# A change to a kernel

A Trainium2 kernel in Tile for eight cores. Each change is traced through the code before it is run; then its result is given, and at the end why.

## The inputs

From the reference program:

~~~python
D_MODEL = 1024
BATCH = 1
SEQ = 256
DEPTH = 2
CHUNK = 64
EPS = 1e-6
HG_HEADS = 4
HG_DK = 128
HG_DV = 128
HG_WIDTH = HG_HEADS * HG_DV
SW_HEADS = 8
KV_HEADS = 2
GROUP = SW_HEADS // KV_HEADS
HEAD_DIM = 64
SW_WIDTH = SW_HEADS * HEAD_DIM
KV_WIDTH = KV_HEADS * HEAD_DIM
WINDOW = 128
W_CHUNKS = WINDOW // CHUNK
IN_WIDTH = 4 * HG_WIDTH + SW_WIDTH + 2 * KV_WIDTH + 2 * D_MODEL
D_FF = 3584
N_EXPERTS = 8
TOP_K = 2
N_DENSE = (DEPTH + 1) // 2
N_MOE = DEPTH // 2
PLE_DIM = 256
kernel_name = "hybrid_hgrn2_swa_moe_trunk"
_drawn_inputs = setup_float32
def setup_float32(seed: int = 0) -> dict:
    key = jax.random.key(0)
    ks = jax.random.split(key, 24)
    f32 = jnp.float32
    def nrm(k, shape, fan_in):
        return jax.random.normal(k, shape, f32) * fan_in ** -0.5
    def gain(k, shape):
        return 1.0 + 0.02 * jax.random.normal(k, shape, f32)
    return {
        "x": jax.random.normal(ks[0], (BATCH, SEQ, D_MODEL), f32),
        "p": jax.random.normal(ks[1], (DEPTH, BATCH, SEQ, PLE_DIM), f32),
        "lb_logits": jax.random.normal(ks[2], (DEPTH, HG_WIDTH), f32),
        "g_mix": gain(ks[3], (DEPTH, D_MODEL)),
        "w_in": nrm(ks[4], (DEPTH, D_MODEL, IN_WIDTH), D_MODEL),
        "q_norm": gain(ks[5], (DEPTH, HEAD_DIM)),
        "k_norm": gain(ks[6], (DEPTH, HEAD_DIM)),
        "sinks": 0.5 * jax.random.normal(ks[7], (DEPTH, SW_HEADS), f32),
        "hgrn_norm": gain(ks[8], (DEPTH, HG_WIDTH)),
        "w_pa": nrm(ks[9], (DEPTH, HG_WIDTH, D_MODEL), HG_WIDTH),
        "w_pb": nrm(ks[10], (DEPTH, SW_WIDTH, D_MODEL), SW_WIDTH),
        "w_o": nrm(ks[11], (DEPTH, D_MODEL, D_MODEL), D_MODEL),
        "g_ffn": gain(ks[12], (DEPTH, D_MODEL)),
        "w_dense_gate": nrm(ks[13], (N_DENSE, D_MODEL, D_FF), D_MODEL),
        "w_dense_up": nrm(ks[14], (N_DENSE, D_MODEL, D_FF), D_MODEL),
        "w_dense_down": nrm(ks[15], (N_DENSE, D_FF, D_MODEL), D_FF),
        "w_router": nrm(ks[16], (N_MOE, D_MODEL, N_EXPERTS), D_MODEL),
        "w_moe_gate": nrm(ks[17], (N_MOE, N_EXPERTS, D_MODEL, D_FF), D_MODEL),
        "w_moe_up": nrm(ks[18], (N_MOE, N_EXPERTS, D_MODEL, D_FF), D_MODEL),
        "w_moe_down": nrm(ks[19], (N_MOE, N_EXPERTS, D_FF, D_MODEL), D_FF),
        "g_ple": gain(ks[20], (DEPTH, D_MODEL)),
        "w_ple_gate": nrm(ks[21], (DEPTH, D_MODEL, D_MODEL), D_MODEL),
        "w_ple_up": nrm(ks[22], (DEPTH, PLE_DIM, D_MODEL), PLE_DIM),
    }
def setup_float32(seed=0):
    import zlib
    import numpy as np
    out = dict(_drawn_inputs(seed))
    spreads = {}
    factors = {'q_norm': 6.389, 'k_norm': 3.697, 'sinks': 8.0, 'g_ple': 8.0}
    for name, (base, spread) in spreads.items():
        noise = np.random.default_rng([zlib.crc32(name.encode()), seed]).standard_normal(out[name].shape)
        drawn = base * np.exp(spread * noise) if base else spread * noise
        out[name] = __import__('jax').numpy.asarray(drawn.astype(out[name].dtype))
    for name, factor in factors.items():
        out[name] = (out[name] * factor).astype(out[name].dtype)
    return out
def setup_inputs():
    return {k: jnp.asarray(v).astype(jnp.bfloat16) for k, v in setup_float32(0).items()}
~~~

## The kernel

This version passes the check below. Parts that the changes do not touch are left out, as marked.

~~~python
from concourse import mybir
import concourse.bass as bass
A = mybir.AluOpType
AF = mybir.ActivationFunctionType
AX = mybir.AxisListType
BF = mybir.dt.bfloat16
F16 = mybir.dt.float16
F32 = mybir.dt.float32
G8 = [list(range(8))]
ALL = ("core_a", "core_b", "hbm")
HEAD = ("core_a", "core_b")
EPS = 1e-6
CAP = 88
MORE = (256 - CAP + 1) // 2
RING = 27
DEPTH_Q = 6
NSEM = 20
def input_shard_spec():
    return {
        "lb_logits": (None, HEAD),
        "sinks": (None, ALL),
        "hgrn_norm": (None, HEAD),
# ... lines 23 to 37 left out
def kernel(tc, ins, outs):
    nc = tc.nc
    V, S, P, T, Y = nc.vector, nc.scalar, nc.gpsimd, nc.tensor, nc.sync
# ... lines 41 to 45 left out
    with ExitStack() as es:
# ... lines 47 to 51 left out
        tmp = es.enter_context(tc.sbuf_pool(name="tmp", bufs=1))
        psp = es.enter_context(tc.psum_pool(name="psp", bufs=8))
        def ps(dt=F32):
            return psp.tile([128, 512 if dt == F32 else 1024], dt, tag="ps", name="ps")
# ... lines 56 to 58 left out
        SYNC = mybir.DependencyInfo(mybir.DependencyClass.Sync, mybir.DependencyReason.DATA)
        def ins_of(i):
            return getattr(i, "ins", i)
        def load(out, in_):
            inst = ins_of(Y.dma_start(out=out, in_=in_))
            if hold[0] is not None:
                tc.add_manual_dep(inst, hold[0].name, SYNC, reason="gate")
            elif len(paced) >= DEPTH_Q:
                tc.add_manual_dep(inst, paced[-DEPTH_Q].name, SYNC, reason="pace")
            paced.append(inst)
            return inst
        def later(t, fn):
            pending.append((t, fn))
        small = []
        def stream(gate, us, extra=0):
            hold[0] = ins_of(gate)
            for _ in range(extra):
                small.pop(0)()
            while pending and us > 0:
                t, fn = pending.pop(0)
                fn()
                us -= t
        NOSYNC = mybir.DependencyInfo(mybir.DependencyClass.NoSync, mybir.DependencyReason.DATA)
        bank_last = {}
        def after(i, prev):
            tc.add_manual_dep(ins_of(i), ins_of(prev).name, NOSYNC, reason="order")
            return i
        def in_bank_order(out, i):
            prev = bank_last.get(out.tensor.name)
            if prev is not None:
                after(i, prev)
            bank_last[out.tensor.name] = i
            return i
        def mm(out, lhsT, rhs, start, stop):
            return in_bank_order(out, T.matmul(out, lhsT, rhs, start=start, stop=stop))
        def tr(out, in_, ident):
            return in_bank_order(out, T.transpose(out, in_, ident))
        def chunk():
            return ring.tile([128, 2048], BF, tag="ring", name="ring")
        pbuf = cst.tile([128, 2048], F16, name="pbuf")
        xt = act.tile([128, 28 * CAP], BF, tag="ma", name="xt")[:, 0:2048].rearrange("p (t f) -> p t f", t=2)
        Y.dma_start(out=xt[:, 0, :], in_=ins["x"][0, 0:128, :])
        Y.dma_start(out=xt[:, 1, :], in_=ins["x"][0, 128:256, :])
        misc = cst.tile([128, 512], F16, name="misc")
        grow = cst.tile([16, 128], BF, name="grow")
        S.dma_start(out=grow[:], in_=ins["g_mix"][:, :].rearrange("l (k f) -> (l k) f", f=128))
        grow2 = cst.tile([8, 128], BF, name="grow2")
        crev, tri, ones16, id16 = (misc[:, i * 128:(i + 1) * 128] for i in range(4))
# ... lines 107 to 110 left out
        idf = cst.tile([128, 128], F32, name="idf")
        idb = cst.tile([128, 128], BF, name="idb")
        idbi = V.tensor_copy(idb[:], id16)
        onesb = cst.tile([128, 1], BF, name="onesb")
        V.memset(onesb[:], 1.0)
        mhalf = cst.tile([128, 4], F32, name="mhalf")
        V.memset(mhalf[:], -0.5)
        halves = cst.tile([128, 2], F32, name="halves")
        V.memset(halves[:, 0:1], 0.0)
        V.memset(halves[:, 1:2], 1.0)
        epsc = cst.tile([128, 1], F32, name="epsc")
        V.memset(epsc[:], EPS)
        wz = cst.tile([128, 512], F16, name="wz")
        V.memset(wz[:], 0.0)
        dummy = cst.tile([128, 1], F32, name="dummy")
        S.activation(dummy[:], epsc[:], AF.Softplus)
        flag = cst.tile([128, 1], F32, name="flag")
        V.tensor_copy(flag[:], halves[:, bass.ds(half, 1)])
        row = cst.tile([1, 2, 256], BF, name="row")
        snr = cst.tile([1, 2], BF, name="snr")
        onerow = cst.tile([1, 128], BF, name="onerow")
        V.memset(onerow[:], 1.0)
        onerf = cst.tile([1, 128], F32, name="onerf")
        V.memset(onerf[:], 1.0)
        W = [dict(), dict()]
        def load_win(l, between=None, between2=None):
            w = ins["w_in"][l].rearrange("(k p) f -> p k f", p=128)
            d = W[l]
            def sec(nm, width):
                c = chunk()
                d["_" + nm] = c[:, 0:8 * width].rearrange("p (k f) -> p k f", k=8)
                d[nm] = c[:].rearrange("p (k s f) -> p k s f", k=8, s=2) if width == 256 else d["_" + nm]
            def put(nm, a, b, reg, off):
                load(d["_" + nm][:, :, a:b], w[:, :, bass.ds(reg + off, b - a)])
            r = [lambda: (sec("fi", 256), put("fi", 0, 128, head * 128, 512)),
# ... lines 146 to 158 left out
        def load_small(l):
            d = W[l]
            pap = ins["w_pa"][l].rearrange("(k p) f -> p k f", p=128)
            pbp = ins["w_pb"][l].rearrange("(k p) f -> p k f", p=64)
            wop = ins["w_o"][l].rearrange("(p k) f -> p k f", p=128)
            def new(nm, n):
                d[nm] = wsm.tile([128, n, 128], BF, tag=nm, name=f"{nm}{l}")
            return [lambda: (new("pa", 4), load(d["pa"][:], pap)),
                    lambda: (new("pb", 8), load(d["pb"][0:64], pbp)),
                    lambda: (new("wo", 8), load(d["wo"][:], wop))]
        def load_ple(l):
            d = W[l]
            def new(nm, shape):
                d[nm] = wsm.tile([128] + shape, BF, tag=nm, name=f"{nm}{l}")
            return [lambda: (new("p", [2, 256]), load(d["p"][:], ins["p"][l, 0].rearrange("(t p) f -> p t f", p=128))),
                    lambda: (new("pu", [2, 128]), load(d["pu"][:], ins["w_ple_up"][l].rearrange("(p k) f -> p k f", p=128))),
                    lambda: (new("pg", [8, 128]), load(d["pg"][:], ins["w_ple_gate"][l].rearrange("(p k) f -> p k f", p=128)))]
        cmat = cst.tile([128, 1024], F16, name="cmat")
        mask = cst.tile([128, 1024], F16, name="mask")
        wr_b = cst.tile([128, 8], BF, name="wr_b")
        halft = cst.tile([128, 128], F16, name="halft")
        V.memset(halft[:], 0.5)
        V.memset(mask[:], 0.0)
        def half_of(t, lv, side):
            n, h = 1 << lv, 64 >> lv
            return t.rearrange("p (n s j) -> p s j n", n=n, s=2)[:, side]
        def select(out, in_, lv, sn, sj, base, cm):
            n, h = 1 << lv, 64 >> lv
            pat = [p for p in ([sj, h], [sn, n]) if p[1] > 1] if (h > 1 or n > 1) else [[0, 1]]
            if h == 1:
                out, in_ = out[:, 0, :], in_[:, 0, :]
            if n == 1:
                out, in_ = out[:, :, 0], in_[:, :, 0]
            return P.affine_select(out=out, in_=in_, pattern=pat, compare_op=A.is_ge, fill=0.0, base=base, channel_multiplier=cm)
        def decay_consts(lv):
            h = 64 >> lv
            cl = cmat[:, lv * 128:(lv + 1) * 128]
            select(half_of(cl, lv, 1), half_of(tri, lv, 1), lv, -2 * h, 0, -h, 1)
            select(half_of(cl, lv, 0), half_of(crev, lv, 0), lv, 2 * h, 0, h - 1, -1)
        def mask_consts(lv, prev):
            h = 64 >> lv
            u = half_of(mask[:, lv * 128:(lv + 1) * 128], lv, 1)
            after(select(u, half_of(halft[:], lv, 1), lv, -2 * h, 0, 0, 1), prev)
            select(u, u, lv, 2 * h, 0, h - 1, -1)
# ... lines 203 to 205 left out
        def tiny_loads(prev):
            def pq(out, in_):
                return after(P.dma_start(out=out, in_=in_), prev)
            for nm, s in (("q_norm", 0), ("k_norm", 1)):
                pq(row[0:1, 0, :].rearrange("o (l s d) -> o l s d", l=2, s=2)[:, :, s, :], ins[nm][:, :].unsqueeze(0))
            pq(snr[:], ins["sinks"][:, :].rearrange("l o -> o l"))
            for i, nm in enumerate(("g_ffn", "g_ple", "hgrn_norm", "lb_logits")):
                i = pq(grow2[2 * i:2 * i + 2, :], ins[nm][:, :])
            for lv in range(4):
                mask_consts(lv, i)
        def tiny_loads2(prev):
            for lv in range(4, 7):
                mask_consts(lv, prev)
            i = after(P.tensor_scalar(mask[:, 896:1024], id16, 0.5, None, A.mult), prev)
            after(P.dma_start(out=wr_b[:], in_=ins["w_router"][0]), i)
            after(P.dma_start(out=row[0:1, 1, :].rearrange("o (l f) -> o l f", l=2), in_=ins["lb_logits"][:, :].unsqueeze(0)), i)
# ... lines 222 to 226 left out
        fu = [chunk(), chunk()]
        def load_ff(nm, tl, i):
            src = ins[nm][0].rearrange("(k p) f -> p k f", p=128)
            load(tl[i][:, 0:1792].rearrange("p (k f) -> p k f", k=4), src[:, 4 * i:4 * i + 4, :])
        def load_fd(i):
            load(fd[i][0:112, :].rearrange("p (k f) -> p k f", k=2),
                 ins["w_dense_down"][0].rearrange("(k p) f -> p k f", p=112)[:, 2 * i:2 * i + 2, :])
# ... lines 234 to 250 left out
        def moe_chunk(lst, src, kk):
            c = chunk()
            load(c[:].rearrange("p (k f) -> p k f", k=kk), src)
            lst.append(c)
# ... lines 255 to 261 left out
        def last_down():
            c = chunk()
            for i in range(2):
                load(c[:, i * 1024:(i + 1) * 1024], dsrc[:, 26 + i, :])
            md.append(c)
# ... lines 267 to 269 left out
        xb = [cst.tile([128, 2048], F16, name=f"xb{i}") for i in range(3)]
        sgs = [cst.tile([128, 8, 2], F32, name=f"sgs{i}") for i in range(4)]
        sgm = cst.tile([128, 8, 18], F32, name="sgm")
# ... lines 273 to 275 left out
        def next_buf():
            turn[0] += 1
            return xb[(turn[0] - 1) % 3][:].rearrange("p (r f) -> p r f", r=8)
        SPREAD = "R (p k) f -> S (R p) k f"
        def send(out, in_, pat="R p f -> S p R f", a2a=False):
            r = free_sems.pop(0)
            inc = cc.remote_dma_broadcast_einops(out, in_, remote_sem=r, **({"rearrange": pat} if a2a else {"repeat": pat}), **({"sizes": {"k": 8}} if pat == SPREAD else {}))
            cc.wait_inc(r, inc, acquire=[out])
        def keep_warm(dep, n, prev=None):
            wps = ps()
            for _ in range(n):
                i = mm(wps[:], dep, wz[:], start=True, stop=True)
                if prev is not None:
                    after(i, prev)
        keep_warm(wz[:, 0:128], 6)
        gcol = cst.tile([128, 24], F32, name="gcol")
        lnlb = cst.tile([128, 128], F32, name="lnlb")
        qkg = cst.tile([128, 2, 2, 64], F32, name="qkg")
        snk = cst.tile([128, 2], F32, name="snk")
        wr = cst.tile([128, 8], F32, name="wr")
        ssq = act.tile([128, 2], F32, name="ssq0")
        sqk = tmp.tile([128, 1024], F16, tag="Dq", name="sqk", bufs=1)
        for tt in range(2):
            sqi = S.activation(sqk[:], xt[:, tt, :], AF.Square, accum_out=ssq[:, tt:tt + 1])
        pow_last = [None]
        def rstd_of(ssq_ap, n, width, nm):
            r2 = act.tile([128, 4], F32, tag="rt" + nm, name="rt" + nm)
            pow_last[0] = P.tensor_tensor(r2[:, 0:width], ssq_ap, mhalf[:, 0:width], A.pow)
            return ssq_ap, r2
        def token_diag(rt, prev=None):
            dg = tmp.tile([128, 2, 128], F16, tag="dg", name="dg")
            for tt in range(2):
                i = V.tensor_scalar(dg[:, tt, :], id16, rt[:, tt:tt + 1], 32.0, A.mult, A.mult)
                if prev is not None:
                    after(i, prev)
            return dg
        def token_bcast(dg):
            bp = ps()
            mm(bp[:, 0:256], ones16, dg[:].rearrange("p t f -> p (t f)"), start=True, stop=True)
            return bp
        def to_rb(bp, prev=None):
            rb = tmp.tile([128, 256], F32, tag="rb", name="rb")
            i = V.tensor_copy(rb[:], bp[:, 0:256])
            if prev is not None:
                after(i, prev)
            return rb
        gcol2 = cst.tile([128, 8], F32, name="gcol2")
        gfh = cst.tile([128, 2], F32, name="gfh")
        gmix1 = cst.tile([128, 1], F32, name="gmix1")
        kab = cst.tile([128, 2, 2], F32, name="kab")
        ghalf = cst.tile([128, 2], F32, name="ghalf")
        def qk_consts(prev):
            bp2 = ps()
            mm(bp2[:, 0:256], onerow[:], row[0:1, 0, :], start=True, stop=True)
            mm(bp2[:, 256:258], onerow[:], snr[:], start=True, stop=True)
            bv = bp2[:, 0:256].rearrange("p (l s d) -> p l s d", l=2, s=2)
            after(V.tensor_scalar(qkg[:, :, 0, :], bv[:, :, 0, :], 0.125, None, A.mult), prev)
            after(V.tensor_copy(qkg[:, :, 1, :], bv[:, :, 1, :]), prev)
            after(V.tensor_copy(snk[:], bp2[:, 256:258]), prev)
            after(V.tensor_copy(idf[:], id16), prev)
        def gain_consts(prev, pe_prev):
            gps2 = ps(BF)
            after(tr(gps2[:, 0:8], grow2[:, :], idb[0:8, 0:8]), pe_prev)
            after(V.tensor_copy(gcol2[:], gps2[:, 0:8]), prev)
            V.tensor_scalar(ghalf[:], gcol2[:, 4:6], -0.5 * 128 ** 0.5, None, A.mult)
            V.tensor_scalar(gfh[:], gcol2[:, 0:2], 0.5, None, A.mult)
            after(V.tensor_copy(gmix1[:], gcol[:, bass.ds(pid + 8, 1)]), prev)
        xsl = tmp.tile([128, 2, 128], BF, tag="xsl", name="xsl")
        hT = gat.tile([128, 8, 256], F16, tag="hT", name="hT")
# ... lines 345 to 347 left out
        for tt in range(2):
            for k in range(8):
                i = tr(xps[k // 2][:, k % 2 * 256 + tt * 128:k % 2 * 256 + tt * 128 + 128], xt[:, tt, k * 128:(k + 1) * 128], idb[:])
                if prev is not None:
                    after(i, prev)
                prev = i
# ... lines 354 to 356 left out
        for k in range(8):
            src = xps[k // 2][:, k % 2 * 256:k % 2 * 256 + 256]
            if k // 2 == 3:
                S.activation(hT[:, k, :], src, AF.Copy, scale=gcol[:, k:k + 1])
            else:
                V.tensor_scalar(hT[:, k, :], src, gcol[:, k:k + 1], None, A.mult)
        def own_half(hT):
            hown = gat.tile([128, 8, 128], F16, tag="hown", name="hown")
            V.tensor_copy(hown[:, 0:4, :], hT[:, 0:4, bass.ds(half * 128, 128)])
            i = V.tensor_copy(hown[:, 4:8, :], hT[:, 4:8, bass.ds(half * 128, 128)])
            return hown, i
        hown0, hoi = own_half(hT)
        after(V.tensor_scalar(ssq[:], ssq[:], 1024 * EPS, None, A.add), gci)
        V.memset(kab[:, 0, 0:1], -0.5)
        V.memset(kab[:, 0, 1:2], 0.5)
        ms, rt = rstd_of(ssq[:], 1024, 2, "x")
        tiny_loads(pow_last[0])
        scl = (ms, rt, token_diag(rt, hoi))
        after(V.tensor_copy(xsl[:], xt[:, :, bass.ds(pid * 128, 128)]), gci)
        pt = ps(BF)
        for tt in range(2):
            lt = after(tr(pt[:, tt * 128:(tt + 1) * 128], xsl[:, tt, :], idb[:]), prev)
        keep_warm(wz[:, 0:128], 3, lt)
        xs = act.tile([128, 256], F32, tag="xr", name="xs0", bufs=3)
        after(V.tensor_copy(xs[:], pt[:, 0:256]), hoi)
        def ple_up(l):
# ... lines 383 to 386 left out
            pT = tmp.tile([128, 512], BF, tag="pT", name="pT")
            V.tensor_copy(pT[:], pt[:, 0:512])
            pp = ps()
            for kk in range(2):
                if l == 0:
                    mm(pp[:, 0:256], W[l]["pu"][:, kk, :], pT[:, kk * 256:(kk + 1) * 256], start=kk == 0, stop=kk == 1)
            if l == 1:
                for tt in range(2):
                    for kk in range(2):
                        mm(pp[:, tt * 128:(tt + 1) * 128], pT[:, kk * 256 + tt * 128:kk * 256 + tt * 128 + 128], W[l]["pu"][:, kk, :], start=kk == 0, stop=kk == 1)
            pu = act.tile([128, 256], F32, tag="pu", name=f"pu{l}")
            V.tensor_scalar(pu[:], pp[:, 0:256], 0.5, None, A.mult)
            return pu
        st_done = [None]
        def stats_payload(x_sl, width, nm, hxf=None, xs_=1.0):
            sq = tmp.tile([128, 256], BF, tag="sq", name="sq")
            sqi = S.activation(sq[:], x_sl, AF.Square, scale=xs_)
            if nm == "mix1":
                after(S.activation(lnlb[:], lnlb[:], AF.Softplus), sqi)
            sp = ps()
            for tt in range(2):
                mm(sp[:, tt * width:tt * width + 1], sq[:, tt * 128:(tt + 1) * 128], onesb[:, 0:1], start=True, stop=True)
                if width > 1:
                    mm(sp[:, tt * width + 1:tt * width + 9], hxf[:, tt * 128:(tt + 1) * 128], wr[:], start=True, stop=True)
            st = act.tile([128, 2 * width], F32, name="st" + nm)
            if width == 1:
                st_done[0] = V.tensor_scalar(st[:], sp[:, 0:2], 128 * EPS, None, A.add)
            else:
                stv, spv = (a.rearrange("p (t c) -> p t c", t=2) for a in (st[:], sp[:, 0:2 * width]))
                V.tensor_scalar(stv[:, :, 0:1], spv[:, :, 0:1], 128 * EPS, None, A.add)
                st_done[0] = V.tensor_copy(stv[:, :, 1:], spv[:, :, 1:])
            return st
        def norm_gather(x_sl, gc, nm, nload, nwarm=8, data_first=False, xs_=1.0, diag=True, pat="R p f -> S p R f"):
            pay = act.tile([128, 256], F16, tag="pay", name="pay" + nm, bufs=4)
            done = V.tensor_scalar(pay[:], x_sl, gc, None, A.mult)
            hg = next_buf()
            sg = sgs.pop(0)
            if data_first:
                send(hg, pay[:], pat)
            st = stats_payload(x_sl, 1, nm, xs_=xs_)
            send(sg[:], st[:])
            if not data_first:
                send(hg, pay[:], pat)
            stream(st_done[0], nload)
            keep_warm(pay[:, 0:128], nwarm)
            s2 = act.tile([128, 2], F32, name="s2" + nm)
            V.tensor_reduce(s2[:], sg[:].rearrange("p r c -> p c r"), AX.X, A.add)
            ms, rt = rstd_of(s2[:], 1024, 2, "x")
            return hg, (ms, rt, token_diag(rt) if diag else None)
        def mixer(l, hT, scl, nl, hl, hown=None):
            w = W[l]
            ms, rt, dg = scl
            nrt = tmp.tile([128, 5], F32, tag="nrt", name="nrt")
            rown = nrt[:, 2:3]
            V.tensor_copy(rown, rt[:, bass.ds(half, 1)])
            V.tensor_scalar(nrt[:, 0:1], rown, -32.0, None, A.mult)
            V.tensor_scalar(nrt[:, 1:2], rt[:, 0:1], -32.0, None, A.mult)
            V.tensor_scalar(nrt[:, 3:5], rt[:, 0:2], 32.0, None, A.mult)
            if hown is None:
                hown, _ = own_half(hT)
            fiw = w["fi"].rearrange("p k s f -> p k (s f)")
            fps = ps()
            for t in (0, 1) if l == 0 else (1, 0):
                for k in range(8):
                    mm(fps[:, t * 256:t * 256 + 256], hown[:, k, :] if t == 0 else hT[:, k, 0:128], fiw[:, k, :], start=k == 0, stop=k == 7)
            fv = fps[:].rearrange("p (t s f) -> p t s f", t=2, s=2)
            lf = tmp.tile([128, 2, 128], F16, tag="lf", name="lf")
            iv = tmp.tile([128, 2, 128], F16, tag="iv", name="iv")
            if l == 0:
                for t in range(2):
                    sl = S.activation(lf[:, t, :], fv[:, t, 0, :], AF.Softplus, scale=nrt[:, t:t + 1])
            else:
                zb = tmp.tile([128, 2, 128], F32, tag="zb", name="zb")
                l1 = tmp.tile([128, 2, 128], F32, tag="l1", name="l1")
                for t in (1, 0):
                    V.scalar_tensor_tensor(zb[:, t, :], fv[:, t, 0, :], nrt[:, t:t + 1], lnlb[:], A.mult, A.subtract)
                    S.activation(l1[:, t, :], fv[:, t, 0, :], AF.Softplus, scale=nrt[:, t:t + 1])
                for t in (1, 0):
                    sl = S.activation(zb[:, t, :], zb[:, t, :], AF.Softplus)
                    V.tensor_tensor(lf[:, t, :], l1[:, t, :], zb[:, t, :], A.subtract)
            sps = ps()
            for tt in range(2):
                for k in range(8):
                    mm(sps[:, tt * 192:tt * 192 + 192], hT[:, k, tt * 128:(tt + 1) * 128], w["sw"][:, k, :], start=k == 0, stop=k == 7)
            qk = sps[:, 0:384].rearrange("p (t c) -> p t c", t=2)[:, :, 0:128]
            sq2 = tmp.tile([128, 2, 128], F32, tag="sq2", name="sq2")
            sqi = after(S.activation(sq2[:], qk, AF.Square), sl)
            bp = token_bcast(dg)
            qps = ps()
# ... lines 476 to 478 left out
            D = tmp.tile([128, 8, 128], F16, tag="D", name="D", bufs=1)
            eps_ = []
            for b in range(2):
                ep = ps()
                epl = after(mm(ep[:], lf[:, 0, :], cmat[:, b * 512:(b + 1) * 512], start=True, stop=True), qpl)
                eps_.append(ep)
            gp = ps()
            gate_mm = lambda sl: [mm(gp[:, s * 256:(s + 1) * 256], w["gt"][:, k, s, :], hT[:, k, :], start=k == 0, stop=k == 7) for s in sl for k in range(8)]
            rbo = tmp.tile([128, 128], F32, tag="rbo", name="rbo")
            rboi = V.tensor_copy(rbo[:], bp[:, bass.ds(half * 128, 128)])
            zq = tmp.tile([128, 3, 128], F32, tag="zq", name="zq")
            zqi = V.tensor_tensor(zq[:], qps[:, 0:384].rearrange("p (a f) -> p a f", a=3), rbo[:].unsqueeze(1).broadcast_to([128, 3, 128]), A.mult)
            th = tmp.tile([128, 3, 128], F32, tag="sg", name="sg", bufs=1)
            tht = after(S.activation(th[:], zq[:], AF.Tanh, scale=0.5), sqi)
            for b in range(2):
                tht = after(S.activation(D[:, b * 4:b * 4 + 4, :].rearrange("p a f -> p (a f)"), eps_[b][:], AF.Exp, scale=-1.0), tht)
            for t in range(2):
                tht = after(S.activation(iv[:, t, :], fv[:, t, 1, :], AF.Copy, scale=nrt[:, t:t + 1]), tht)
            if l == 0:
                qk_consts(zqi)
            rp = ps()
            after(mm(rp[:, 0:128], crev, lf[:, 1, :], start=True, stop=True), epl)
            kd = tmp.tile([128, 128], F32, tag="kd", name="kd")
            tht = after(S.activation(kd[:], rp[:, 0:128], AF.Exp, scale=-1.0), tht)
            kp = tmp.tile([128, 128], F32, tag="kp", name="kp")
            after(S.activation(kp[:], lf[:, 1, :], AF.Exp, scale=-1.0), tht)
            P.tensor_scalar(kp[:], kp[:], -0.5, 0.5, A.mult, A.add)
            kd2 = tmp.tile([128, 128], F16, tag="kd2", name="kd2")
            V.scalar_tensor_tensor(kd2[:], kd[:], flag[:, 0:1], kp[:], A.mult, A.mult)
            spl = mm(rp[:, 128:256], kd2[:], iv[:, 1, :], start=True, stop=True)
            st = tmp.tile([128, 128], F16, tag="st", name="st")
            V.tensor_copy(st[:], rp[:, 128:256])
            ss = tmp.tile([128, 2, 2], F32, tag="ss", name="ss")
            V.tensor_reduce(ss[:].rearrange("p s t -> p t s"), sq2[:].rearrange("p t (s d) -> p t s d", s=2), AX.X, A.add)
            ev = tmp.tile([128, 2, 2], F32, tag="ev", name="ev")
            V.tensor_scalar(ev[:], ms[:, 0:2].unsqueeze(1).broadcast_to([128, 2, 2]), EPS / 1024, None, A.mult)
            V.scalar_tensor_tensor(ev[:], ss[:], 1.0 / 64, ev[:], A.mult, A.add)
            rq = tmp.tile([128, 2, 2], F32, tag="rq", name="rq")
# ... lines 517 to 520 left out
            qn = tmp.tile([128, 2, 2, 64], F32, tag="qn", name="qn")
# ... lines 522 to 531 left out
            kk = tmp.tile([128, 128], F16, tag="kk", name="kk")
            V.tensor_scalar(kk[:], th[:, 0, :], kab[:, l, 0:1], kab[:, l, 1:2], A.mult, A.add)
            q = tmp.tile([128, 128], F16, tag="q", name="q")
            V.scalar_tensor_tensor(q[:], th[:, 1, :], 1.0, zq[:, 1, :], A.add, A.mult)
            qkT = tmp.tile([64, 512], F32, tag="qkT", name="qkT", bufs=1)
# ... lines 537 to 541 left out
            Dq = tmp.tile([128, 8, 128], F16, tag="Dq", name="Dq", bufs=1)
            Dk = tmp.tile([128, 7, 128], F16, tag="Dk", name="Dk", bufs=1)
            Sm = tmp.tile([128, 1024], F16, tag="Sm", name="Sm", bufs=1)
# ... lines 545 to 547 left out
            def levels(b):
                nk = 4 - b
                V.tensor_tensor(Dk[:, 4 * b:4 * b + nk, :], D[:, 4 * b:4 * b + nk, :], kk[:].unsqueeze(1).broadcast_to([128, nk, 128]), A.mult)
                dq_last[0] = V.tensor_tensor(Dq[:, 4 * b:4 * b + 4, :], D[:, 4 * b:4 * b + 4, :], q[:].unsqueeze(1).broadcast_to([128, 4, 128]), A.mult)
                sp = ps()
                for i in range(4):
                    lv = b * 4 + i
                    if lv < 7:
                        mm(sp[:, i * 128:(i + 1) * 128], Dk[:, lv, :], Dq[:, lv, :], start=True, stop=True)
                    else:
                        mm(sp[:, i * 128:(i + 1) * 128], kk[:], q[:], start=True, stop=True)
                return sp
            def masked(b, sp, prev):
                smi = V.tensor_tensor(Sm[:, b * 512:(b + 1) * 512], sp[:], mask[:, b * 512:(b + 1) * 512], A.mult)
                if prev is not None:
                    after(smi, prev)
                smi_last[0] = smi
                for i in range(4):
                    mm(op[:, 0:128], Sm[:, (4 * b + i) * 128:(4 * b + i + 1) * 128], iv[:, 0, :], start=b + i == 0, stop=False)
# ... lines 567 to 579 left out
            mx = tmp.tile([128, 10], F32, tag="mx", name="mx")
# ... lines 581 to 583 left out
            pr = tmp.tile([128, 2, 128], F16, tag="pr", name="pr")
# ... lines 585 to 600 left out
            v3 = tmp.tile([128, 3, 64], F16, tag="v3", name="v3")
# ... lines 602 to 605 left out
            pT = tmp.tile([128, 256], F16, tag="prT", name="prT")
            S.activation(pT[:], pps[:, 0:256], AF.Copy)
            pay = act.tile([128, 256], F16, tag="pay", name=f"ypay{l}", bufs=4)
            sq = tmp.tile([128, 128], F32, tag="osq", name="osq")
            so = tmp.tile([128, 2], F32, tag="so", name="so")
            S.activation(sq[:], op[:, 0:128], AF.Square, accum_out=so[:, 0:1])
            o16 = tmp.tile([128, 128], F16, tag="o16", name="o16")
            o16i = V.tensor_copy(o16[:], op[:, 0:128])
            ro = tmp.tile([128, 1], F32, tag="ro", name="ro")
            V.tensor_scalar(so[:, 1:2], so[:, 0:1], 128 * EPS, None, A.add)
            P.tensor_tensor(ro[:], so[:, 1:2], mhalf[:, 0:1], A.pow)
            gs = tmp.tile([128, 128], F32, tag="gs", name="gs")
# ... lines 618 to 624 left out
            dgo = tmp.tile([128, 128], F16, tag="dgo", name="dgo")
# ... lines 626 to 632 left out
            for i in gate_mm([1]):
                gl = after(i, dgm)
            keep_warm(wz[:, 0:128], 3 - l, gl)
            rb = to_rb(bp, done)
            gt = tmp.tile([128, 2, 256], F32, tag="gt", name="gt", bufs=1)
            V.tensor_tensor(gt[:], gp[:].rearrange("p (s f) -> p s f", s=2), rb[:].unsqueeze(1).broadcast_to([128, 2, 256]), A.mult)
            gtf = gt[:].rearrange("p s f -> p (s f)")
            S.activation(gtf, gtf, AF.Tanh, scale=0.5)
            pap = ps()
            for h in range(4):
                mm(pap[:, 0:256], w["pa"][:, h, :], yg[:, 2 * h:2 * h + 2, 0:128], start=h == 0, stop=h == 3)
            pbp = [ps(), ps()]
            for h in range(8):
                for par in range(2):
                    b = par * 64
                    pbl = mm(pbp[par][:, 0:128], w["pb"][b:b + 64, h, :], yg[b:b + 64, h, 128:256], start=h == 0, stop=h == 7)
            keep_warm(wz[:, 0:128], 3, pbl)
            m1 = tmp.tile([128, 256], F32, tag="m1", name="m1")
            V.scalar_tensor_tensor(m1[:], gt[:, 0, :], 1.0, pap[:, 0:256], A.add, A.mult)
            m2 = tmp.tile([128, 256], F32, tag="m2", name="m2")
# ... lines 653 to 655 left out
            mp = act.tile([128, 256], F16, tag="pay", name=f"mpay{l}", bufs=4)
            done = V.tensor_tensor(mp[:], m1[:], m2[:], A.add)
            m_g = next_buf()
            send(m_g, mp[:], SPREAD)
            stream(done, nl[1], l)
            if l == 0:
                after(V.tensor_copy(wr[:], wr_b[:]), done)
                rowd = cst.tile([1, 128], F32, name="rowd")
                after(V.tensor_tensor(rowd[:], row[0:1, 1, 0:128], row[0:1, 1, 128:256], A.subtract), done)
                lps = ps()
                mm(lps[:, 0:128], onerf[:], rowd[:], start=True, stop=True)
                V.tensor_copy(lnlb[:], lps[:, 0:128])
            keep_warm(mp[:, 0:128], 4)
            wp = ps()
            add_split(wp[:, 0:256], hl)
            for k in range(8):
                wol = mm(wp[:, 0:256], w["wo"][:, k, :], m_g[:, k, :], start=False, stop=k == 7)
            keep_warm(wz[:, 0:128], 2, wol)
            return wp[:, 0:256]
        def split16(x_sl, f, nm):
            hl = tmp.tile([128, 2, 256], F16, tag="hl", name="hl" + nm)
            V.tensor_scalar(hl[:, 0, :], x_sl, f, None, A.mult)
            V.scalar_tensor_tensor(hl[:, 1, :], x_sl, f, hl[:, 0, :], A.mult, A.subtract)
            return hl
        def add_split(out, hl):
            for i in range(2):
                mm(out, id16, hl[:, i, :], start=i == 0, stop=False)
        def reduce_scatter(part, done, hl, nload, l):
            rx = next_buf()
            send(rx, part, "R p S f -> S p R f", a2a=True)
            stream(done, nload)
            pu = ple_up(l)
            keep_warm(part[:, 0, 0:128], 4)
            rp = ps()
            add_split(rp[:, 0:256], hl)
            for r in range(8):
                mm(rp[:, 0:256], id16, rx[:, r, :], start=False, stop=r == 7)
            return rp[:, 0:256], pu
        def keep(x_ps, f, nm):
            x = act.tile([128, 256], F32, tag="xr", name="x" + nm, bufs=3)
            V.tensor_scalar(x[:], x_ps, f, None, A.mult)
            return x
        def ple(l, x_ps, pu, nload):
            hT, (_, _, dg) = norm_gather(x_ps, gcol2[:, 2 + l:3 + l], f"ple{l}", nload, nwarm=7, pat=SPREAD)
            x_sl = keep(x_ps, 1.0, f"2_{l}")
            rb = to_rb(token_bcast(dg))
            pp = ps()
            for k in range(8):
                mm(pp[:, 0:256], W[l]["pg"][:, k, :], hT[:, k, :], start=k == 0, stop=k == 7)
            th = tmp.tile([128, 256], F32, tag="th", name="th")
            V.tensor_tensor(th[:], pp[:, 0:256], rb[:], A.mult)
            S.activation(th[:], th[:], AF.Tanh, scale=0.5)
            V.scalar_tensor_tensor(th[:], th[:], 1.0, pu[:], A.add, A.mult)
            xn = act.tile([128, 256], F32, tag="xr", name=f"xn{l}", bufs=3)
            V.tensor_tensor(xn[:], x_sl[:], th[:], A.add)
            return xn
        def ple_out(l, x_ps, pu):
            hT, (_, rt, _) = norm_gather(x_ps, gcol2[:, 2 + l:3 + l], f"ple{l}", 99, nwarm=7, diag=False, pat=SPREAD)
            x_sl = keep(x_ps, 1.0, f"2_{l}")
            xp = ps()
            for tt in range(2):
                tr(xp[:, tt * 128:(tt + 1) * 128], x_sl[:, tt * 128:(tt + 1) * 128], idf[:])
            xT = tmp.tile([128, 2, 128], F32, tag="xT", name="xT")
            V.tensor_copy(xT[:].rearrange("p t f -> p (t f)"), xp[:, 0:256])
            rh = tmp.tile([128, 2], F32, tag="rh", name="rh")
            V.tensor_scalar(rh[:], rt[:, 0:2], 16.0, None, A.mult)
            opay = act.tile([128, 2, 128], BF, name="opay")
            th = tmp.tile([128, 2, 128], F32, tag="th", name="th")
            for tt in range(2):
                pp = ps()
                for k in range(8):
                    mm(pp[:, 0:128], hT[:, k, tt * 128:(tt + 1) * 128], W[l]["pg"][:, k, :], start=k == 0, stop=k == 7)
                S.activation(th[:, tt, :], pp[:, 0:128], AF.Tanh, scale=rh[:, tt:tt + 1])
                V.scalar_tensor_tensor(th[:, tt, :], th[:, tt, :], 1.0, pu[:, tt * 128:(tt + 1) * 128], A.add, A.mult)
                V.tensor_tensor(opay[:, tt, :], xT[:, tt, :], th[:, tt, :], A.add)
            return opay
        wp = mixer(0, hT, scl, (2.9, 3.0), split16(xs[:], 2.0, "a0"), hown0)
        hT, (_, _, dg) = norm_gather(wp, gfh[:, 0:1], "ffn0", 15.2, nwarm=5, data_first=True, xs_=0.5)
        x1 = keep(wp, 0.5, "1_0")
        hl = split16(x1[:], 1.0, "b0")
        av = tmp.tile([128, 4, 256], F16, tag="Sm", name="av", bufs=1)
        for m in range(4):
            pgu = ps()
            for s, tl in enumerate((fg, fu)):
                for k in range(8):
                    wv = tl[k // 4][:, 0:1792].rearrange("p (k f) -> p k f", k=4)
                    mm(pgu[0:112, s * 256:(s + 1) * 256], wv[:, k % 4, m * 112:m * 112 + 112], hT[:, k, :], start=k == 0, stop=k == 7)
            if m == 0:
                rb = to_rb(token_bcast(dg))
            th = tmp.tile([128, 256], F32, tag="fth", name="fth")
            gu = tmp.tile([128, 2, 256], F32, tag=("D", "Dq")[m % 2], name="gu", bufs=1)
            V.tensor_tensor(gu[0:112], pgu[0:112, :].rearrange("p (s f) -> p s f", s=2), rb[0:112, :].unsqueeze(1).broadcast_to([112, 2, 256]), A.mult)
            S.activation(th[0:112, :], gu[0:112, 0, :], AF.Tanh, scale=0.5)
            z = tmp.tile([128, 256], F32, tag="fz", name="fz")
            P.tensor_tensor(z[0:112, :], gu[0:112, 0, :], gu[0:112, 1, :], A.mult)
            V.tensor_scalar(th[0:112, :], th[0:112, :], 0.5, 0.5, A.mult, A.add)
            V.tensor_tensor(av[0:112, m, :], th[0:112, :], z[0:112, :], A.mult)
        part = pbuf[:].rearrange("p (d f) -> p d f", d=8)
        for d in range(0, 8, 2):
# ... lines 755 to 759 left out
            if d % 4:
                done = V.tensor_copy(part[:, d:d + 2, :].rearrange("p a f -> p (a f)"), dp[:])
            else:
                S.activation(part[:, d:d + 2, :].rearrange("p a f -> p (a f)"), dp[:], AF.Copy)
        lbt = cst.tile([128, 1], F32, name="lbt")
        tc.add_manual_dep(ins_of(V.tensor_tensor(lbt[:], gcol2[:, 6:7], gcol2[:, 7:8], A.subtract)), ins_of(done).name,
                          mybir.DependencyInfo(mybir.DependencyClass.NoSync, mybir.DependencyReason.DATA), reason="order")
        S.activation(lbt[:], lbt[:], AF.Tanh, scale=0.5)
        V.tensor_scalar(kab[:, 1, 0:1], lbt[:], -0.25, -0.25, A.mult, A.add)
        V.tensor_scalar(kab[:, 1, 1:2], lbt[:], 0.25, 0.25, A.mult, A.add)
        x2p, pu = reduce_scatter(part, done, hl, 3, 0)
        xn = ple(0, x2p, pu, 3.9)
        hT, scl = norm_gather(xn[:], gmix1[:, 0:1], "mix1", 14.8, nwarm=5)
        wp = mixer(1, hT, scl, (3, 3), split16(xn[:], 2.0, "a1"))
        hxf = tmp.tile([128, 256], F32, tag="hxf", name="hxf")
        V.tensor_scalar(hxf[:], wp, gfh[:, 1:2], None, A.mult)
        st = stats_payload(wp, 9, "moe", hxf, xs_=0.5)
        hx16 = tmp.tile([128, 256], F16, tag="hx16", name="hx16")
        V.tensor_copy(hx16[:], hxf[:])
        pt = ps(F16)
        for tt in range(2):
            tr(pt[:, tt * 128:(tt + 1) * 128], hx16[:, tt * 128:(tt + 1) * 128], id16)
        hpay = act.tile([128, 256], F16, tag="pay", name="hpay", bufs=4)
        done = V.tensor_copy(hpay[:], pt[:, 0:256])
        htm = next_buf()
        sg = sgm
        send(sg[:], st[:])
        send(htm, hpay[:])
        stream(done, 999)
        x1 = keep(wp, 0.5, "1_1")
        hl = split16(x1[:], 1.0, "b1")
        keep_warm(hpay[:, 0:128], 5)
        L = act.tile([128, 2, 9], F32, name="L")
        V.tensor_reduce(L[:].rearrange("p t c -> p (t c)"), sg[:].rearrange("p r c -> p c r"), AX.X, A.add)
        _, rt = rstd_of(L[:, :, 0], 1024, 2, "x")
        m8 = act.tile([128, 2, 8], F32, name="m8")
        for tt in range(2):
            V.max(m8[:, tt, :], L[:, tt, 1:9])
        own = act.tile([128, 2], F32, name="own")
        V.tensor_copy(own[:], L[:, :, bass.ds(pid + 1, 1)].rearrange("p t o -> p (t o)"))
        iota = act.tile([128, CAP], F32, name="iota")
        P.iota(iota[:], pattern=[[1, CAP]], base=1, channel_multiplier=0, allow_small_or_imprecise_dtypes=True)
        sel16 = act.tile([128, 2], F16, name="sel16")
        V.tensor_tensor(sel16[:], own[:], m8[:, :, 1], A.is_ge)
        cp = ps()
        mm(cp[:, 0:2], tri, sel16[:], start=True, stop=False)
        mm(cp[:, 1:2], ones16, sel16[:, 0:1], start=False, stop=True)
        pos = act.tile([128, 2], F32, name="pos")
        V.tensor_tensor(pos[:], sel16[:], cp[:, 0:2], A.mult)
        gate = act.tile([128, 2], F32, name="gate")
        cnt = act.tile([128, 2], mybir.dt.int32, name="cnt")
        def gates(prev):
            dd = act.tile([128, 2], F32, name="dd")
            after(V.tensor_tensor(dd[:], m8[:, :, 1], m8[:, :, 0], A.subtract), prev)
            V.tensor_tensor(dd[:], dd[:], rt[:, 0:2], A.mult)
            w2 = act.tile([128, 2], F32, name="w2")
            S.activation(w2[:], dd[:], AF.Tanh, scale=16.0)
            is1 = act.tile([128, 2], F32, name="is1")
# ... lines 818 to 821 left out
            sel8 = act.tile([128, 2, 8], F16, name="sel8")
# ... lines 823 to 828 left out
            fullest = act.tile([128, 1], F32, name="fullest")
            V.tensor_reduce(fullest[:], ncp[:, 0:8], AX.X, A.max)
            V.tensor_copy(cnt[:, 1:2], fullest[:])
        def gather(n):
            Pd = act.tile([128, 2, CAP], F16, tag="Pd", name="Pd")
            for tt in range(2):
                pd = V.tensor_scalar(Pd[:, tt, 0:n], iota[:, 0:n], pos[:, tt:tt + 1], rt[:, tt:tt + 1], A.is_equal, A.mult)
            hs = act.tile([128, 8, CAP], F16, tag="hs", name="hs")
# ... lines 837 to 847 left out
        def scatter_weights(n, clear=False):
            Pg = act.tile([128, 2, CAP], F16, tag="Pg", name="Pg")
            for tt in range(2):
                V.tensor_scalar(Pg[:, tt, 0:n], iota[:, 0:n], pos[:, tt:tt + 1], gate[:, tt:tt + 1], A.is_equal, A.mult)
            pgp = ps(F16)
            for tt in range(2):
                tr(pgp[0:n, tt * 128:(tt + 1) * 128], Pg[:, tt, 0:n], id16)
            PgT = act.tile([128, 256], F16, tag="PgT", name="PgT")
            if clear:
                after(P.memset(PgT[:], 0.0), pd)
            V.tensor_copy(PgT[0:n, :], pgp[0:n, 0:256])
            return PgT
        def swiglu(n, gc, uc, hs, out):
            pg_ = ps()
            pu_ = ps()
            for pt_, c in ((pg_, gc), (pu_, uc)):
                wv = c[:].rearrange("p (k f) -> p k f", k=8)
                for i in range(2):
                    for k in range(8):
                        mm(pt_[:, i * n:(i + 1) * n], wv[:, k, i * 128:(i + 1) * 128], hs[:, k, 0:n], start=k == 0, stop=k == 7)
            th = tmp.tile([128, 2 * CAP], F32, tag="mth", name="mth")
            S.activation(th[:, 0:2 * n], pg_[:, 0:2 * n], AF.Tanh, scale=0.5)
            z = tmp.tile([128, 2 * CAP], F32, tag="mz", name="mz")
            V.scalar_tensor_tensor(z[:, 0:2 * n], th[:, 0:2 * n], 1.0, pg_[:, 0:2 * n], A.add, A.mult)
            two = lambda a: a[:, 0:2 * n].rearrange("p (a c) -> p a c", a=2)
            V.scalar_tensor_tensor(out, two(z), 0.5, two(pu_), A.mult, A.mult)
        def down(n, yp, c, m, first, last):
            wv = c[:].rearrange("p (k f) -> p k f", k=2)
            for i in range(2):
                for hh in range(2):
                    mm(yp[hh][0:n, :], m[:, i, 0:n], wv[:, i, hh * 512:(hh + 1) * 512], start=first and i == 0, stop=last and i == 1)
        def scatter(n, ys, PgT):
            for d in range(0, 8, 2):
                dp = ps()
                for q_ in range(2):
                    mm(dp[:, q_ * 256:(q_ + 1) * 256], ys[0:n, (d + q_) * 128:(d + q_ + 1) * 128], PgT[0:n, :], start=True, stop=True)
                pv = more[:, d:d + 2, :].rearrange("p a f -> p (a f)")
                V.tensor_tensor(pv, pv, dp[:], A.add)
        pgall = xb[1][:].rearrange("p (r f) -> p r f", r=8)
        more = gat.tile([128, 8, 256], F16, tag="hT", name="more")
        hs, pd = gather(CAP)
        after(P.memset(more[:], 0.0), pd)
        ma = act.tile([128, 28, CAP], F16, tag="ma", name="ma")
        for j in range(14):
# ... lines 892 to 894 left out
            if j == 2:
                PgT = scatter_weights(CAP, True)
                send(pgall, PgT[:])
        pu = ple_up(1)
# ... lines 899 to 903 left out
        yT = tmp.tile([128, 8, CAP], F16, tag="D", name="yT", bufs=1)
        ys = tmp.tile([128, 1024], F16, tag="Dq", name="ys", bufs=1)
# ... lines 906 to 911 left out
                V.tensor_copy(dst, src)
        for b in range(4):
            tp = ps(F16)
            for d in range(2):
                tr(tp[0:CAP, d * 128:(d + 1) * 128], yT[:, 2 * b + d, :], id16)
            if b % 2:
                S.activation(ys[0:CAP, b * 256:b * 256 + 256], tp[0:CAP, 0:256], AF.Copy)
            else:
                V.tensor_copy(ys[0:CAP, b * 256:b * 256 + 256], tp[0:CAP, 0:256])
        rx = xb[0][:, 0:1024].rearrange("p (r f) -> p r f", r=8)
        send(rx, ys[:].rearrange("p (s f) -> p s f", s=8), "R p S f -> S p R f", a2a=True)
        keep_warm(yT[:].rearrange("p a c -> p (a c)")[:, 0:128], 3)
        n_own = nc.values_load(cnt[0:1, 0:1], min_val=0, max_val=256)
        n_max = nc.values_load(cnt[0:1, 1:2], min_val=0, max_val=256)
        with tc.If(n_own > CAP):
            acc = chunk()[:].bitcast(F32)
            V.tensor_scalar(pos[:], pos[:], -float(CAP), None, A.add)
            with tc.For_i(0, 2, 1):
                hs, _ = gather(MORE)
                PgT = scatter_weights(MORE)
                V.memset(acc, 0.0)
                with tc.For_i(0, 14, 1) as j:
                    cs = [chunk() for _ in range(3)]
                    for c, src, kk in ((cs[0], gsrc[:, :, bass.ds(j * 256, 256)], 8), (cs[1], usrc[:, :, bass.ds(j * 256, 256)], 8), (cs[2], dsrc[:, bass.ds(j * 2, 2), :], 2)):
                        Y.dma_start(out=c[:].rearrange("p (k f) -> p k f", k=kk), in_=src)
                    m2 = act.tile([128, 2, CAP], F16, tag="ma", name="m2")
                    swiglu(MORE, cs[0], cs[1], hs, m2[:, :, 0:MORE])
                    yp = [ps(), ps()]
                    down(MORE, yp, cs[2], m2, True, True)
                    for hh in range(2):
                        av2 = acc[0:MORE, hh * 512:(hh + 1) * 512]
                        V.tensor_tensor(av2, av2, yp[hh][0:MORE, :], A.add)
                ys2 = tmp.tile([128, 1024], F16, tag="D", name="ys2", bufs=1)
                V.tensor_copy(ys2[0:MORE, :], acc[0:MORE, :])
                scatter(MORE, ys2, PgT)
                V.tensor_scalar(pos[:], pos[:], -float(MORE), None, A.add)
        rxm = pbuf[:].rearrange("p (r f) -> p r f", r=8)
        send(rxm, more[:], "R p S f -> S p R f", a2a=True)
        with tc.If(n_max > CAP):
            mp = ps()
            for r in range(8):
                mm(mp[:, 0:256], id16, rxm[:, r, :], start=r == 0, stop=r == 7)
            V.tensor_tensor(x1[:], x1[:], mp[:, 0:256], A.add)
            V.tensor_copy(hl[:, 0, :], x1[:])
            V.tensor_tensor(hl[:, 1, :], x1[:], hl[:, 0, :], A.subtract)
        keep_warm(wz[:, 0:128], 3)
        rp = ps()
        add_split(rp[:, 0:256], hl)
        for r in range(8):
            mm(rp[:, 0:256], rx[0:CAP, r, :], pgall[0:CAP, r, :], start=False, stop=r == 7)
        x2p = rp[:, 0:256]
        turn[0] += 2
        opay = ple_out(1, x2p, pu)
        og = xb[0][:].bitcast(BF).rearrange("p (t r f) -> p t r f", t=2, r=8)
        for tt, eng in enumerate((Y, S)):
            send(og[:, tt], opay[:, tt, :])
            eng.dma_start(out=outs[0][0, tt * 128:(tt + 1) * 128, :], in_=og[:, tt].rearrange("p r f -> p (r f)"))
~~~

## The check

Each version is built for the chip and then run in the instruction-level simulator with its race detector on. The run must end, and the outputs must be finite and agree with the reference within bounds. A version can fail by a data race, a semaphore race, a deadlock, NaN or inf, wrong values, a read of memory that it has not written, or a refusal by the build. The simulator fills memory that was never written with NaN and refuses most reads of bytes that still belong to an earlier tile. Tile gives a tile its slot at its first write; tiles of one tag take their slots in the order in which the code first writes them, while other ready work may be reordered; a deadlock over slots is found when the kernel is built.

## Change 1, to the kernel above

~~~diff
--- before.py
+++ after.py
@@ -398,9 +398,10 @@
             V.tensor_scalar(pu[:], pp[:, 0:256], 0.5, None, A.mult)
             return pu
         st_done = [None]
-        def stats_payload(x_sl, width, nm, hxf=None, xs_=1.0):
+        sq_done = [None]
+        def stats_payload(x_sl, width, nm, hxf=None, xs_=1.0, unit=1.0):
             sq = tmp.tile([128, 256], BF, tag="sq", name="sq")
-            sqi = S.activation(sq[:], x_sl, AF.Square, scale=xs_)
+            sqi = sq_done[0] = S.activation(sq[:], x_sl, AF.Square, scale=xs_)
             if nm == "mix1":
                 after(S.activation(lnlb[:], lnlb[:], AF.Softplus), sqi)
             sp = ps()
@@ -410,20 +411,22 @@
                     mm(sp[:, tt * width + 1:tt * width + 9], hxf[:, tt * 128:(tt + 1) * 128], wr[:], start=True, stop=True)
             st = act.tile([128, 2 * width], F32, name="st" + nm)
             if width == 1:
-                st_done[0] = V.tensor_scalar(st[:], sp[:, 0:2], 128 * EPS, None, A.add)
+                st_done[0] = V.tensor_scalar(st[:], sp[:, 0:2], unit, 128 * EPS * unit, A.mult, A.add)
             else:
                 stv, spv = (a.rearrange("p (t c) -> p t c", t=2) for a in (st[:], sp[:, 0:2 * width]))
                 V.tensor_scalar(stv[:, :, 0:1], spv[:, :, 0:1], 128 * EPS, None, A.add)
                 st_done[0] = V.tensor_copy(stv[:, :, 1:], spv[:, :, 1:])
             return st
-        def norm_gather(x_sl, gc, nm, nload, nwarm=8, data_first=False, xs_=1.0, diag=True, pat="R p f -> S p R f"):
+        def norm_gather(x_sl, gc, nm, nload, nwarm=8, data_first=False, xs_=1.0, diag=True, pat="R p f -> S p R f", unit=1.0):
             pay = act.tile([128, 256], F16, tag="pay", name="pay" + nm, bufs=4)
-            done = V.tensor_scalar(pay[:], x_sl, gc, None, A.mult)
             hg = next_buf()
             sg = sgs.pop(0)
             if data_first:
+                V.tensor_scalar(pay[:], x_sl, gc, None, A.mult)
                 send(hg, pay[:], pat)
-            st = stats_payload(x_sl, 1, nm, xs_=xs_)
+            st = stats_payload(x_sl, 1, nm, xs_=xs_, unit=unit)
+            if not data_first:
+                after(V.tensor_scalar(pay[:], x_sl, gc, None, A.mult), sq_done[0])
             send(sg[:], st[:])
             if not data_first:
                 send(hg, pay[:], pat)
@@ -710,22 +713,20 @@
             V.tensor_tensor(xn[:], x_sl[:], th[:], A.add)
             return xn
         def ple_out(l, x_ps, pu):
-            hT, (_, rt, _) = norm_gather(x_ps, gcol2[:, 2 + l:3 + l], f"ple{l}", 99, nwarm=7, diag=False, pat=SPREAD)
+            hT, (_, rt, _) = norm_gather(x_ps, gcol2[:, 2 + l:3 + l], f"ple{l}", 99, nwarm=7, diag=False, pat=SPREAD, unit=1.0 / 256)
             x_sl = keep(x_ps, 1.0, f"2_{l}")
             xp = ps()
             for tt in range(2):
                 tr(xp[:, tt * 128:(tt + 1) * 128], x_sl[:, tt * 128:(tt + 1) * 128], idf[:])
             xT = tmp.tile([128, 2, 128], F32, tag="xT", name="xT")
             V.tensor_copy(xT[:].rearrange("p t f -> p (t f)"), xp[:, 0:256])
-            rh = tmp.tile([128, 2], F32, tag="rh", name="rh")
-            V.tensor_scalar(rh[:], rt[:, 0:2], 16.0, None, A.mult)
             opay = act.tile([128, 2, 128], BF, name="opay")
             th = tmp.tile([128, 2, 128], F32, tag="th", name="th")
             for tt in range(2):
                 pp = ps()
                 for k in range(8):
                     mm(pp[:, 0:128], hT[:, k, tt * 128:(tt + 1) * 128], W[l]["pg"][:, k, :], start=k == 0, stop=k == 7)
-                S.activation(th[:, tt, :], pp[:, 0:128], AF.Tanh, scale=rh[:, tt:tt + 1])
+                S.activation(th[:, tt, :], pp[:, 0:128], AF.Tanh, scale=rt[:, tt:tt + 1])
                 V.scalar_tensor_tensor(th[:, tt, :], th[:, tt, :], 1.0, pu[:, tt * 128:(tt + 1) * 128], A.add, A.mult)
                 V.tensor_tensor(opay[:, tt, :], xT[:, tt, :], th[:, tt, :], A.add)
             return opay
@@ -921,6 +922,8 @@
         rx = xb[0][:, 0:1024].rearrange("p (r f) -> p r f", r=8)
         send(rx, ys[:].rearrange("p (s f) -> p s f", s=8), "R p S f -> S p R f", a2a=True)
         keep_warm(yT[:].rearrange("p a c -> p (a c)")[:, 0:128], 3)
+        rp = ps()
+        add_split(rp[:, 0:256], hl)
         n_own = nc.values_load(cnt[0:1, 0:1], min_val=0, max_val=256)
         n_max = nc.values_load(cnt[0:1, 1:2], min_val=0, max_val=256)
         with tc.If(n_own > CAP):
@@ -948,15 +951,8 @@
         rxm = pbuf[:].rearrange("p (r f) -> p r f", r=8)
         send(rxm, more[:], "R p S f -> S p R f", a2a=True)
         with tc.If(n_max > CAP):
-            mp = ps()
             for r in range(8):
-                mm(mp[:, 0:256], id16, rxm[:, r, :], start=r == 0, stop=r == 7)
-            V.tensor_tensor(x1[:], x1[:], mp[:, 0:256], A.add)
-            V.tensor_copy(hl[:, 0, :], x1[:])
-            V.tensor_tensor(hl[:, 1, :], x1[:], hl[:, 0, :], A.subtract)
-        keep_warm(wz[:, 0:128], 3)
-        rp = ps()
-        add_split(rp[:, 0:256], hl)
+                mm(rp[:, 0:256], id16, rxm[:, r, :], start=False, stop=False)
         for r in range(8):
             mm(rp[:, 0:256], rx[0:CAP, r, :], pgall[0:CAP, r, :], start=False, stop=r == 7)
         x2p = rp[:, 0:256]
~~~

### Trace

1. The diff in order.
- `stats_payload`: new list `sq_done` holds the Square instruction; new argument `unit`; the `width == 1` evacuation becomes mult then add.
- `norm_gather`: new `unit`; when `data_first` is false, the write of `pay` (tag "pay", F16) moves behind the stats code, with an edge to `sq_done[0]`.
- `ple_out`: passes `unit=1.0 / 256`; `rh` goes; the Tanh takes `scale=rt[:, tt:tt + 1]`.
- Tail: `rp` (tag "ps", one bank) and `add_split` move ahead of `values_load` and the first `tc.If`; the second `If` accumulates `rxm` straight into `rp`; `mp`, the updates of `x1` and `hl`, and a `keep_warm` go.

2. Arithmetic of `unit`. `V.tensor_scalar(st[:], sp[:, 0:2], unit, 128 * EPS * unit, A.mult, A.add)` gives (sp + 128·EPS)·unit. The default 1.0 yields the old value for ffn0, ple0 and mix1. In `ple_out`, eight cores' sums add up to (ssq + 1024·EPS)/256, and `A.pow` with -0.5 gives 16 times the old `rt`. The old code computed `rt * 16.0` into `rh`. The two agree. Is the scaled `ms` used with its old unit? `hT, (_, rt, _)` discards it, and `diag=False` means no `token_diag` applies its 32.0. The `width` 9 path ignores `unit`, and its caller passes none. Values match.

3. Operands. `rt` is `r2`, F32 [128, 4] in SBUF, of which `rt[:, 0:2]` is written by `P.tensor_tensor(r2[:, 0:width], ...)` with width 2. Slices 0:1 and 1:2 are therefore written before the Tanh reads them, and a [128,1] pointer scale is legal on ScalarE. The writer is now GpSimd and the reader ScalarE, a dependency that Tile tracks by tile access. Could another "rtx" tile take the slot first? The printed code calls `rstd_of` for "x" no more after the ple1 call. The longer life costs nothing.

4. Order of `pay`. Before: V read `x_sl`, then S read it. Now, for ple0, ple1 and mix1, S squares first and `after(V.tensor_scalar(pay[:], ...), sq_done[0])` follows. For ple0 and ple1 `x_sl` is a PSUM bank. Can V and S read the bank together? The Trainium skill's PSUM page counts reads against reads of one bank and quadrant as a collision. Tile's bank tracker serializes any same-bank pair of two engines within a tensor, in either program order, and both reads name the same tensor. The added NoSync edge points the same way as program order, Square to `pay`, so it makes no cycle; it is not what the synchronisation rests on. For mix1, `x_sl` is SBUF `xn`, where two reads do not conflict.

5. Is `pay` written before its readers? In the not-`data_first` path, the write precedes `send(sg...)`, `send(hg, pay[:], pat)` and `keep_warm(pay[:, 0:128], nwarm)`. In the `data_first` path (ffn0) it precedes the first `send`. Each call writes it once. `done` was local and unread: `stream` takes `st_done[0]`. `sq_done[0]` is set inside `stats_payload` just before, so it is the current Square. V now has the `st` evacuation ahead of `pay` in code order; `st` waits only for matmuls on `sq`, none of which needs `pay`. No cycle.

6. The accumulation in `rp`. `add_split` issues two matmuls with `id16` on `hl[:, 0, :]` and `hl[:, 1, :]`: start True then False, stop False. Without overflow, the eight `rx` matmuls follow with start False, the last with stop True: the old sum. With overflow, r=0..7 add `rxm[:, r, :]` first, all start False, then `rx`. The first start cleared the bank's bits and set those of columns 0:256, so each later one adds. The skill says the stop flag has no observable effect on hardware, so leaving the group open across the branch changes no value.

7. Can another group's start clear `rp`'s bits? The first `If` runs many groups with start=True. `rp` has a later reader, so its slot stays live; two live tiles never share a bank, and first_mm clears only its own 2 KiB bank. The `rp` bits survive all passes of `For_i(0, 2, 1)` and `For_i(0, 14, 1)`.

8. Slots. The pool has 8 banks; `rp` now holds one through the first `If`, leaving 7. The inner trip takes `pg_`, `pu_` and two `yp`: 4 live at most by code, each with its evacuation inside the trip. Trips 0, 7 and 13 need the same 4. `scatter_weights` takes one, `scatter` one per d in 0, 2, 4, 6. `gather` is partly left out; nothing printed shows it needing eight at once. Does a release of an earlier bank wait on `rp`? The evacuations read their own tiles, `acc` and `more`, none of which depends on `rp`. No slot cycle shows. After the branch, `ple_out` uses `sp`, a warm bank, `xp` and two `pp` beside `rp`, as formerly.

9. `hl` and `x1`. `hl` is written by `split16(x1[:], 1.0, "b1")` long before the moved read. Formerly overflow changed `x1` and rewrote `hl`; now nothing does. Does anybody still need the updated `x1`? The printed tail reads only `rp`, with `x2p = rp[:, 0:256]`. The overflow term enters PSUM directly as F16 `rxm` times identity, without the intermediate re-split, so the sum is at least as exact.

10. Branch edges. `in_bank_order` links the r=0 matmul in the `If` to `add_split`, and the first `rx` matmul to the last one in the `If`. All run on TensorE, whose matmuls start and complete in order per the skill. The edges run forward in program order, so a unit-scheduled `If` sits between them. If the branch is skipped, the PE queue still keeps `add_split` before `rx`. `send(rxm, ...)` with its `wait_inc` stays outside and ahead of the `If`, so no semaphore count depends on the branch. The removed `keep_warm` had only throwaway output.

11. Weighing. Values agree on both branch outcomes, the moved `pay` precedes every read, and no slot cycle is visible. The riskiest new access is `rp` left open over the branches; it is closed by `start=False` in the new loop together with `rp` staying live in its own bank until `x2p` is read. Second is the PSUM read pair in step 4, closed by the bank tracker. A pass is expected, the remaining doubt lying in the edges across the branch.

Verdict before the run: it passes the check (chance of passing: 80 in 100).

### Result

The version deadlocked.

~~~text
concourse.bass_interp.DeadlockException: Deadlock detected!
Tile ps_2315 (needed by I-2296, BassTileConditionalBlock from kernel.py::929) is waiting for a slot of tag 'ps' (without tag= or offset=, a tile's tag is its name) of pool 'psp' (bufs=8); only 1 of that tag's slots is held (by ps_2265), but this control-flow block can't start until as many are free as its body uses.
If the tiles on a line above must be live at the same time, raise bufs= for their tag or give some of them another tag.
Core 0, ins I-2433, InstRemoteDMABroadcastHostgenTriggerAnt from kernel.py::282 deadlocked waiting for instruction I-2423, InstTensorTensor from kernel.py::886 to complete in instruction I-2433
Core 0, ins I-2433, InstRemoteDMABroadcastHostgenTriggerAnt from kernel.py::282 deadlocked waiting for instruction I-2431, InstTensorTensor from kernel.py::886 to complete in instruction I-2433
Core 0, ins I-2434, InstRemoteWaitInc from kernel.py::283 deadlocked waiting for instruction I-2433, InstRemoteDMABroadcastHostgenTriggerAnt from kernel.py::282 to complete in instruction I-2434
Core 0, ins I-2435, BassTileConditionalBlock from kernel.py::953 deadlocked waiting for instruction I-2434, InstRemoteWaitInc from kernel.py::283 to complete in instruction I-2435
Core 0, ins I-2444, InstMatmult from kernel.py::93 deadlocked waiting for instruction I-2443, InstMatmult from kernel.py::93 to start in instruction I-2444
Core 0, ins I-2445, InstMatmult from kernel.py::93 deadlocked waiting for instruction I-2444, InstMatmult from kernel.py::93 to start in instruction I-2445
~~~

## Trying a fix

The message says that the conditional block at line 929, `tc.If(n_own > CAP)`, cannot start until as many 'ps' slots are free as its body uses, and that `ps_2265` holds one. The change moved `rp = ps()` and `add_split` ahead of this block, while `rp` is read after it, so one of eight stays held. The body writes one bank in `scatter_weights`, two in `swiglu`, two `yp` and four in `scatter`: nine printed tiles, so it takes all eight slots. Step 8 counted live tiles instead. The send at 282, its wait at 283, the block at 953 and the later matmuls only queue behind. A repair can open `rp` after the first block. Placing it before the second keeps the accumulation of `rxm`, since that body takes no bank; `bufs=8` already fills PSUM.

~~~diff
--- before.py
+++ after.py
@@ -923,6 +923,4 @@
         send(rx, ys[:].rearrange("p (s f) -> p s f", s=8), "R p S f -> S p R f", a2a=True)
         keep_warm(yT[:].rearrange("p a c -> p (a c)")[:, 0:128], 3)
-        rp = ps()
-        add_split(rp[:, 0:256], hl)
         n_own = nc.values_load(cnt[0:1, 0:1], min_val=0, max_val=256)
         n_max = nc.values_load(cnt[0:1, 1:2], min_val=0, max_val=256)
@@ -951,4 +949,6 @@
         rxm = pbuf[:].rearrange("p (r f) -> p r f", r=8)
         send(rxm, more[:], "R p S f -> S p R f", a2a=True)
+        rp = ps()
+        add_split(rp[:, 0:256], hl)
         with tc.If(n_max > CAP):
             for r in range(8):
~~~

With `rp` first written after the first block, no later-read bank is held when that block asks for eight. The second block needs no 'ps' slot, so `rp` may stay open across it, and its matmuls add with start False on both outcomes. The new risk is small: matmul order edges still cross the second branch. The reordered `pay` write and the `unit` scaling have not been exercised yet and could hide a second fault. A pass is likely. Chance of passing: 84 in 100.

The patched version passed the check.

The run confirms that the block at line 929 starts once `rp` is first written behind it; the patched version was not run on a chip. The patch cures the fault and keeps the accumulation of `rxm` in `rp`; it gives up only issuing `add_split` ahead of the first branch. "Only queue behind" is false: the send, its wait and the second block hold up the release of `rp` and close the circle.

## Why change 1 failed

The deciding rule is in the message: a control-flow block starts only when as many slots of the tag are free as its body uses. It fits the way Tile schedules an `If`, as a discrete unit.

The circle runs through the release of `rp`. Its later matmuls stand in and behind the second `If`, whose body reads `rxm`, the buffer in `acquire=[out]`, and so waits for the count that `cc.wait_inc` announces; `cc.wait_inc` itself holds no engine. That count waits for `send(rxm, more[:], ...)`, and the send waits for the adds into `more` inside the blocked body.

Before the change, `rp = ps()` stood after both blocks, and the second block had only its own `mp`. No printed tile of tag "ps" was held over a block, so at least 9 tiles (part of `gather` is left out) in 8 banks could build.

On a chip. The build stops while the instructions are being ordered, so no program exists and nothing reaches a chip.

The trace in hindsight. Step 8 went wrong. It left 7 banks and counted "4 live at most by code", treating the pool inside the branch as if each evacuation returned a bank for the next tile. That holds for straight-line code; the block asks for its slots before it starts. The step even listed the numbers, which sum to 9: 4 in the inner trip, one in `scatter_weights`, four in `scatter`. Not one bank that the body does not use may be held across such a block.

It also asked only whether a release inside waits on `rp`. The missing question was the opposite: whether the release of `rp` waits on the block. It does, by `scatter` writing `more` and `send(rxm, more[:], ...)` reading it.

Step 7 used "its slot stays live" as a safety reason; that same liveness starved the block. Step 10 found nothing because it followed only the matmul edges and counts, and step 11 repeated the conclusion. The pass of the patched version fits the arithmetic in steps 2 and 6.

To carry over. When a change makes a pool tile live across a Tile `If` or loop, add up the tiles of that tag which the whole body uses, not the peak that is live at once, cap the sum at `bufs` (here at least 9 tiles in 8 banks build while none is held), and compare with `bufs` less the held tiles that the body does not use. Then check whether the held tile's release depends on that block.
